# A change to a kernel

A Trainium2 kernel in raw Bass. Each change is traced through the code before it is run; then its result is given, and at the end why.

## The inputs

From the reference program:

~~~python
D_MODEL = 1024
BATCH = 1
SEQ = 256
DEPTH = 1
DEC_BATCH = 8
DEC_SEQ = 1
PAST_LEN = 2048
PAGE_SIZE = 128
D_CONV = D_MODEL
CONV_W = 3
D_SSM = D_MODEL
SSM_H = 16
SSM_GROUPS = D_SSM // SSM_H
STATE_N = 64
DT_MIN = 0.001
DT_MAX = 0.1
N_EXPERTS = 64
TOP_K = 8
N_ROUTE_GROUPS = 8
TOPK_GROUPS = 4
D_EXPERT = 256
D_SHARED = 256
ROUTED_SCALE = 2.5
LN_EPS = 1e-5
ALPHA = (2.0 * DEPTH) ** 0.25
BETA = (8.0 * DEPTH) ** -0.25
D_IN = 3 * D_CONV + D_SSM + 2 * D_MODEL
kernel_name = "hybrid_shortconv_s5_moe_decode_step"
F32 = jnp.float32
~~~

The reference program's inputs, by name, type and shape:

~~~text
x_prompt: float32 [1, 256, 1024]
x_sample: float32 [8, 1, 1024]
state_conv: float32 [1, 8, 2, 1024]
state_ssm_re: float32 [1, 8, 64, 64]
state_ssm_im: float32 [1, 8, 64, 64]
w_in: float32 [1, 1024, 6144]
b_in: float32 [1, 6144]
conv_w: float32 [1, 3, 1024]
w_conv_out: float32 [1, 1024, 1024]
a_re: float32 [1, 64, 64]
a_im: float32 [1, 64, 64]
log_dt: float32 [1, 64]
ssm_b_re: float32 [1, 64, 64, 16]
ssm_b_im: float32 [1, 64, 64, 16]
ssm_c_re: float32 [1, 64, 16, 64]
ssm_c_im: float32 [1, 64, 16, 64]
ssm_d: float32 [1, 1024]
w_glu: float32 [1, 1024, 1024]
b_glu: float32 [1, 1024]
w_ssm_out: float32 [1, 1024, 1024]
w_o: float32 [1, 1024, 1024]
ln1_g: float32 [1, 1024]
ln1_b: float32 [1, 1024]
w_router: float32 [1, 1024, 64]
router_bias: float32 [1, 64]
w_gate: float32 [1, 64, 1024, 256]
w_up: float32 [1, 64, 1024, 256]
w_down: float32 [1, 64, 256, 1024]
ws_gate: float32 [1, 1024, 256]
ws_up: float32 [1, 1024, 256]
ws_down: float32 [1, 256, 1024]
ln2_g: float32 [1, 1024]
ln2_b: float32 [1, 1024]
~~~

## The kernel

This version passes the check below. Parts that the changes do not touch are left out, as marked.

~~~python
from contextlib import ExitStack
import numpy as np
import concourse.bass as bass
from concourse import mybir
ALU = mybir.AluOpType
ACT = mybir.ActivationFunctionType
AX = mybir.AxisListType
F32 = mybir.dt.float32
I32 = mybir.dt.int32
BF16 = mybir.dt.bfloat16
P = 128
D = 1024
KC = D // P
LP = 256
NS = 8
T = LP + NS
G, H, N = 64, 16, 64
NT = G * N // P
PB = P // 32
SEG = 64
NSEG = LP // SEG
SS = NS // NSEG
ROW = SEG + SS
HC = KC // 2
E = 64
F = 256
FC = F // P
TOPK, RG, TOPG = 8, 8, 4
EG = E // RG
ROUTED_SCALE = 2.5
EPS = 1e-5
ALPHA = 2.0 ** 0.25
TC = 3
US, CG, XC, BG, GA, GB, CONV, GLU, SSM, OUT = (i * KC for i in range(10))
STRIPS = 10 * KC
RING = 4
UNIT = 2
UNITS = NT // UNIT
TURN_AT = 5
X_FROM = CG + 3
Y_AFTER = [34, 35, 37, 38, 40, 41, 43, 44]
V_BIN = 0
V_BGLU = V_BIN + 6 * KC
V_CW = V_BGLU + KC
V_D = V_CW + 3 * KC
V_LN = V_D + KC
V_ARE = V_LN + 4 * KC
V_AIM = V_ARE + NT
V_LDT = V_AIM + NT
V_RB = V_LDT + NT
NV = V_RB + E
EXP_C = [1.0 / 5040, 1.0 / 720, 1.0 / 120, 1.0 / 24, 1.0 / 6, 0.5, 1.0, 1.0]
LN2_HI, LN2_LO = 0.693359375, -2.12194440e-4
PI2_A, PI2_B, PI2_C = 6.28125, 1.9350051879882812e-03, 3.0199159819567e-07
MAGIC = 12582912.0
GONE = -1e30
class Steps:
    def __init__(self, eng, sem):
        self.eng, self.sem, self.n = eng, sem, 0
    def did(self, ins):
        ins.then_inc(self.sem, 1)
        self.n += 1
        return self.n
    def settle(self):
        self.eng.wait_ge(self.sem, self.n)
def build(nc, x_t, w_front, vecs, b_sm, c_sm, h0, conv_state, w_router, w_gu, w_dn,
          o_y, o_conv_p, o_conv_s, o_ssm_p, o_ssm_s):
    with ExitStack() as ctx:
        def sb(name, shape, dt=F32):
            return ctx.enter_context(nc.sbuf_tensor(name, shape, dt))
        def sem(name):
            return ctx.enter_context(nc.semaphore(name))
        def carve(flat, *shapes):
            at, out = 0, []
            for shape in shapes:
                n = int(np.prod(shape))
                names = "abcd"[:len(shape)]
                v = flat[:, at:at + n].rearrange(f"p ({' '.join(names)}) -> p {' '.join(names)}", **{m: k for m, k in zip(names, shape)})
                out.append(v)
                at += n
            assert at <= flat.shape[1], (at, flat.shape)
            return out
        SL = 64
        SLOTS = 4
        PAIRS = E // 2
        BIG = float(1 << 20)
        GU_BANK = 0
        SUM_BANKS = (1, 7, 4, 5)
        SUMS = len(SUM_BANKS)
        MEAN_BANK, SQUARE_BANK = (4, 4), (7, 3)
        SHARED_BANKS = (7, 4, 5, 1)
        LAST_BANKS = (2, 3, 6, 1, 7, 0, 5, 2)
        vec = sb("vec", [P, NV])
        ident = sb("ident", [P, P])
        ones = sb("ones", [P, P])
        tri = sb("tri", [P, P])
        tri16 = sb("tri16", [P, P], BF16)
        ones16 = sb("ones16", [P, P], BF16)
        mu = sb("mu", [P, 3, T])
        sml = sb("sml", [P, 24, NT])
        cst = sb("cst", [P, KC, 2, NS])
        rounds = sb("rounds", [P, 2], I32)
# ... lines 103 to 114 left out
        xt, prod, cosT, sinT, decay, cS, h0s = carve(
            high[:], (2, NSEG, NT, ROW), (2, 4, UNIT * LP), (NT, SEG), (NT, SEG), (NT, ROW), (2, NT, 32), (2, NT, NS))
        x_rows, xg, y_flat = carve(low[:], (2, D), (2, KC, P), (2 * D,))
        y_terms, = carve(y_flat.bitcast(BF16)[:, 0:3 * D], (3, D))
        _, hT = carve(sml[:].rearrange("p a t -> p (a t)"), (64,), (FC, T))
        sil, wts = carve(mu[:].rearrange("p a t -> p (a t)"), (FC, T), (TC, E))
        hT_sl, h_sl, sil_sl = carve(mu[:].rearrange("p a t -> p (a t)"), (FC, 2 * SL), (F,), (F,))
        gu_ring, dn_ring, y_rest, _, gu_4 = carve(high[:], (SLOTS, KC, 2 * F), (SLOTS, FC, D), (D,), (64,), (KC, 2 * F))
        wr = y_rest[:, 0:KC * E].rearrange("p (k e) -> p k e", k=KC)
        xrow = [y_flat[:, 0:D], y_flat[:, D:2 * D], y_rest]
        scores, rt, top8, cmp, before, scores_t = carve(
            xg.rearrange("p u k s -> p (u k s)"),
            (TC, E), (4, TC, E), (TC, RG, 8), (TC, RG, RG), (RG, RG), (TC * P,))
        gu_5, = carve(ring[:].rearrange("p s k m -> p (s k m)"), (KC, 2 * F))
        dn_4, = carve(bgb[:].rearrange("p k t -> p (k t)"), (FC, D))
        dn_5, = carve(us[:].rearrange("p k t -> p (k t)"), (FC, D))
        dn_6, = carve(cgb[:].rearrange("p k t -> p (k t)"), (FC, D))
        SLOT_PAIRS = ((4, 5), (0, 1), (2, 3))
        gu = [gu_ring[:, i] for i in range(SLOTS)] + [gu_4, gu_5]
        dn = [dn_ring[:, i] for i in range(SLOTS)] + [dn_4, dn_5, dn_6]
        val_flat, pos, s_flat, iota, pk_flat, small, group, token_no, sw_flat = carve(
            xT[:].rearrange("p k t -> p (k t)"), (TC * E * 3,), (TC, E), (2 * TC * SL,), (SL,), (TC * E,), (64,), (3, TC, RG), (T,), (T,))
        val, = carve(val_flat.bitcast(BF16), (TC, E, 2, 3))
        S, = carve(s_flat.bitcast(BF16), (2, TC, 2 * SL))
        sw, = carve(sw_flat.bitcast(BF16), (2, T))
        pk, = carve(pk_flat.bitcast(BF16), (TC, E))
        wr_g = y_flat[:, D:D + KC * E].rearrange("p (k e) -> p k e", k=KC)
        logits_t = y_flat[:, D + KC * E:D + KC * E + T]
        meta, dest, gain = carve(sml[:].rearrange("p a t -> p (a t)"), (2, 2), (2, 1), (2, 1))
        r_, x1, sq = xcb[:], cgb[:], us[:]
        acc = xcb[:]
        tok = [P, P, NS]
        x_dram = nc.dram_tensor("x_rows_dram", [T, D], F32, kind="Internal").ap()
        tokid = small[:, 0:TC]
        router_bias = sml[0:E, 23, 0:1]
        psum = ctx.enter_context(nc.psum_tensor("banks", [P, 8, 512], F32))
        Y_BANK = (4, 7)
        s_vec, s_x, s_b, s_c, s_h0, s_cst = (sem(n) for n in ("vec_loaded", "x_loaded", "b_loaded", "c_loaded", "h0_loaded", "cst_loaded"))
        slot_loaded = [sem(f"slot{i}_loaded") for i in range(RING)]
        strips_done = sem("strips_done")
        bank_free = [sem(f"bank{i}_free") for i in range(2)]
        ident_ready = sem("ident_ready")
        before_ready = sem("before_ready")
        tri_ready = sem("tri_ready")
        acc_ready = sem("acc_ready")
        weights_ready = sem("weights_ready")
        weights_out = sem("weights_out")
        weights_read = sem("weights_read")
        scores_cleared = sem("scores_cleared")
        pool_own = sem("pool_own")
# ... lines 165 to 191 left out
        std_ready = sem("std_ready")
        x1_ready = sem("x1_ready")
        logits_ready = sem("logits_ready")
        scores_ready = sem("scores_ready")
        gained = sem("router_gained")
        bias_out = sem("router_bias_out")
        bias_ready = sem("router_bias_ready")
        logits_scaled = sem("logits_scaled")
        scores_turned = sem("scores_turned")
        x1_scaled = sem("x1_scaled")
        y_scaled = sem("y_scaled")
        router_loaded = sem("router_loaded")
        xrow_turned = sem("xrow_turned")
        xrow_ready = sem("xrow_ready")
        rows_stored = sem("rows_stored")
        picks_ready = sem("picks_ready")
# ... lines 208 to 214 left out
        shared_dn = sem("shared_dn")
        shared_used = sem("shared_used")
        gu_in = [[sem(f"gu_slot{i}_half{h}_loaded") for h in range(2)] for i in range(6)]
        dn_in = [sem(f"dn_slot{i}_loaded") for i in range(7)]
        dve_idx = sem("dve_idx")
        shifted = sem("positions_shifted")
        select_ready = sem("select_ready")
        selected = sem("selected")
        idx_ready = sem("idx_ready")
        gathered = [sem(f"gathered{i}") for i in range(2)]
        turned = sem("turned")
        xg_ready = sem("xg_ready")
        gu_done = sem("gu_done")
        silu_done = sem("silu_done")
        hx_ready = sem("hx_ready")
        dn_done = sem("dn_done")
        gain_ready = sem("gain_ready")
        first_term = sem("first_term_ready")
        rest_ready = sem("rest_ready")
        second_term = sem("second_term_ready")
        y_split = sem("y_split")
        rows_moved = sem("rows_moved")
        h_turned = sem("h_turned")
        hT_ready = sem("hT_ready")
        numbers_ready = sem("token_numbers_ready")
# ... lines 240 to 244 left out
        def over_segments(table, k):
            return table[:, UNIT * k:UNIT * k + UNIT].rearrange("p (o t) s -> p o t s", o=1).broadcast_to([P, NSEG, UNIT, SEG])
        def by_segments(ap):
            return ap.rearrange("p t (g s) -> p g t s", s=SEG)
        def half_prod(k, i):
            return prod[:, k % 2, i].rearrange("p (g t s) -> p g t s", t=UNIT, s=SEG)
        def with_sine(c, u, r):
            return prod[:, c % 2, 2 * u + r].rearrange("p (g t s) -> p g t s", t=UNIT, s=SEG)
        def prompt_part(r, k):
            return xt[:, r, :, UNIT * k:UNIT * k + UNIT, 0:SEG]
        def samples(ap):
            return ap.rearrange("p t (g i) -> p g t i", i=SS)
        with nc.Block() as block:
            PER_TURN = 6
            TURNS = (PAIRS - 2) // PER_TURN
            MORE = (6, 5, 5, 6)
            MOST = TURNS + sum(MORE)
            assert 2 + PER_TURN * TURNS == PAIRS and len(MORE) == T // SL
            def n_turns(eng):
                eng.wait_ge(lists_ready, 1)
                return eng.value_load(rounds[0:1, 0:1], min_val=TURNS, max_val=MOST)
            @block.sync
            def _(sp):
                sp.dma_start(vec[:], vecs).then_inc(s_vec, 16)
                sp.dma_start(xT[:], x_t).then_inc(s_x, 16)
                sp.dma_start(ring[:, 0], w_front[0]).then_inc(slot_loaded[0], 16)
# ... lines 271 to 276 left out
                def load_gu(s, w):
                    for h in range(2):
                        sp.dma_start(gu[s][:, HC * h:HC * h + HC], w[:, HC * 2 * F * h:HC * 2 * F * (h + 1)]).then_inc(gu_in[s][h], 16)
                parts = [("gu", 2, 0), ("dn", 2, 0), ("gu", 3, 1), ("dn", 3, 1), ("gu", 0, 4), ("dn", 4, 2), ("gu", 4, 2), ("dn", 5, 3), ("gu", E, 3)]
                for n in range(RING, STRIPS):
# ... lines 282 to 288 left out
                    if n == GLU + 2:
                        sp.wait_ge(fin_ready, 4)
                        sp.dma_start(o_ssm_p, sml[:, 18:20]).then_inc(ssm_stored, 16)
                        sp.dma_start(o_ssm_s, h0s).then_inc(ssm_stored, 16)
                        sp.wait_ge(y_ready_ssm, KC)
                        sp.dma_start(wr, w_router).then_inc(router_loaded, 16)
                    if n > GLU + 2 and n % 2 == 0 and parts:
                        kind, e, s = parts.pop(0)
# ... lines 297 to 303 left out
                load_gu(5, w_gu[1])
                sp.dma_start(dn[4], w_dn[0]).then_inc(dn_in[4], 16)
                sp.wait_ge(stat_out, 2)
                sp.dma_start(dn[5], w_dn[1]).then_inc(dn_in[5], 16)
                for c in range(TC):
                    sp.wait_ge(xrow_ready, c + 1)
                    sp.dma_start(x_dram[c * P:c * P + tok[c]], xrow[c][0:tok[c]]).then_inc(rows_stored, 16)
                sp.wait_ge(shared_gu, 2 * FC)
                load_gu(3, w_gu[5])
                sp.wait_ge(acc_ready, KC)
                sp.dma_start(dn[6], w_dn[E]).then_inc(dn_in[6], 16)
                def refill(it, slots, experts):
                    sp.wait_ge(gu_done, it + 1)
                    for h in range(2):
                        for s, e in zip(slots, experts):
                            sp.dma_start(gu[s][:, HC * h:HC * h + HC], w_gu[bass.ds(e, 1), :, HC * 2 * F * h:HC * 2 * F * (h + 1)].rearrange("o p f -> (o p) f")).then_inc(gu_in[s][h], 16)
                    sp.wait_ge(dn_done, it + 1)
                    for s, e in zip(slots, experts):
                        sp.dma_start(dn[s], w_dn[bass.ds(e, 1)].rearrange("o p f -> (o p) f")).then_inc(dn_in[s], 16)
                sp.wait_ge(lists_ready, 1)
                refills = sp.value_load(rounds[0:1, 1:2], min_val=TURNS - 1, max_val=MOST - 1)
                for it in range(5):
                    refill(it, SLOT_PAIRS[it % 3], [2 * it + 6, 2 * it + 7])
                with sp.Fori(0, refills) as q:
                    for k in range(5, 5 + PER_TURN):
                        refill(q * PER_TURN + k, SLOT_PAIRS[k % 3], [(q * (2 * PER_TURN) + (2 * k + 6 + j)) % E for j in range(2)])
                for h in range(KC // 2):
                    sp.wait_ge(y_ready, 2 * h + 2)
                    sp.dma_start(o_y[:, 2 * h:2 * h + 2], x1[:, 2 * h:2 * h + 2]).then_inc(stored, 16)
                sp.wait_ge(conv_stored, 16 * 3)
                sp.wait_ge(ssm_stored, 16 * 2)
                sp.wait_ge(stored, 16 * (KC // 2))
            @block.gpsimd
            def _(pool):
# ... lines 338 to 340 left out
                st.settle()
                pool.affine_select(out=ident[:], in_=ones[:], pattern=[[-1, P]], compare_op=ALU.is_equal,
                                   fill=0.0, base=0, channel_multiplier=1).then_inc(ident_ready, 1)
                pool.affine_select(out=tri[:], in_=ones[:], pattern=[[1, P]], compare_op=ALU.is_gt,
# ... lines 345 to 358 left out
                for k in range(KC):
                    pool.tensor_scalar(wr_g[:, k], wr[:, k], vec[:, V_LN + k:V_LN + k + 1], None, ALU.mult).then_inc(gained, 1)
                pool.wait_ge(strips_done, STRIPS)
                pool.affine_select(out=before, in_=ones[:, 0:RG * RG].rearrange("p (g h) -> p g h", g=RG), pattern=[[1, RG], [-1, RG]],
                                   compare_op=ALU.is_gt, fill=0.0, base=0, channel_multiplier=0).then_inc(before_ready, 1)
                pool.memset(x_rows, 0.0).then_inc(gathers_cleared, 1)
# ... lines 365 to 372 left out
                def gather(u):
                    pool.sem_inc(rows_moved, 1)
                    pool.indirect_dma_start(x_rows[:, u], None, x_dram, bass.IndirectOffsetOnAxis(ap=idx[:, u:u + 1], axis=0),
                                            bounds_check=last_x, oob_is_err=False).then_inc(gathered[u], 16)
# ... lines 377 to 380 left out
                def gather_next(it, u):
                    pool.wait_ge(idx_ready, it + 3)
                    pool.wait_ge(turned, it + 1)
                    gather(u)
# ... lines 385 to 388 left out
            def _(act):
                act.wait_ge(before_ready, 1)
                act.activation(tri16[:], tri[:], ACT.Copy).then_inc(tri_ready, 1)
                act.wait_ge(angles_ready, 1)
                act.activation(sml[:, 8:10], sml[:, 8:10], ACT.Sin).then_inc(sines_ready, 1)
                act.wait_ge(s_vec, 16)
                def projected(n, out, func):
                    act.wait_ge(strips_done, n + 1)
                    act.activation(out[:, n % KC], psum[:, 5 + n % 2, 0:T], func,
                                   bias=vec[:, V_BIN + n:V_BIN + n + 1]).then_inc(bank_free[n % 2], 1)
                for n in range(US, TURN_AT):
                    projected(n, us, ACT.Identity)
                act.wait_ge(bt_turned, 1)
                for r in range(2):
                    act.activation(bT[:, r].rearrange("p (a c) s -> p a (c s)", a=2), psum[:, 2 * r:2 * r + 2, :], ACT.Copy).then_inc(bt_ready, 1)
                for n in range(TURN_AT, CG):
                    projected(n, us, ACT.Identity)
# ... lines 406 to 411 left out
                for n in range(GA, GB):
                    projected(n, gab, ACT.Sigmoid)
                for n in range(GB, CONV):
                    projected(n, gbb, ACT.Sigmoid)
                act.wait_ge(y_used, KC)
                act.activation(us[:], us[:], ACT.Gelu_apprx_tanh).then_inc(z_ready, 1)
                for n in range(GLU, SSM):
                    act.wait_ge(strips_done, n + 1)
                    act.activation(xcb[:, n % KC], psum[:, 5 + n % 2, 0:T], ACT.Sigmoid,
                                   bias=vec[:, V_BGLU + n % KC:V_BGLU + n % KC + 1]).then_inc(bank_free[n % 2], 1)
                def squares(nth, src):
                    for n in range(KC):
                        act.wait_ge(centered, nth * KC + n + 1)
                        act.activation(sq[:, n], src[:, n], ACT.Square).then_inc(squared, 1)
                    act.wait_ge(var_ready, nth + 1)
                    act.activation(mu[:, 1], mu[:, 0], ACT.Abs_reciprocal_sqrt).then_inc(std_ready, 1)
                squares(0, r_)
                act.activation(sml[0:1, 22, 0:1], ones[0:1, 0:1], ACT.Sigmoid)
                act.wait_ge(bias_out, 1)
                act.activation(router_bias, psum[0:E, 1, 0:1], ACT.Copy).then_inc(bias_ready, 1)
                act.wait_ge(scores_cleared, 1)
                act.wait_ge(bias_ready, 1)
                act.wait_ge(logits_scaled, 1)
                act.activation(scores_t[0:E, 0:T], logits_t[0:E], ACT.Sigmoid, bias=router_bias).then_inc(scores_ready, 1)
                for n in range(KC):
                    act.wait_ge(x1_scaled, n + 1)
                    act.activation(x1[:, n], x1[:, n], ACT.Identity, bias=vec[:, V_LN + KC + n:V_LN + KC + n + 1]).then_inc(x1_ready, 1)
                for c in range(TC):
                    act.wait_ge(xrow_turned, c + 1)
                    act.activation(xrow[c][0:tok[c]], psum[0:tok[c], 2 * (c % 2):2 * (c % 2) + 2].rearrange("p b f -> p (b f)"), ACT.Copy).then_inc(xrow_ready, 1)
                act.wait_ge(logits_ready, 1)
                for n in range(KC):
                    act.wait_ge(x1_ready, n + 1)
                    act.activation(acc[:, n], x1[:, n], ACT.Copy, scale=ALPHA).then_inc(acc_ready, 1)
                turns = n_turns(act)
                def rows_in(u, it):
                    act.wait_ge(turned, it)
                    act.activation(xg[:, u].rearrange("p (b k) s -> p b (k s)", b=2), psum[:, 2:4], ACT.Copy).then_inc(xg_ready, 1)
                rows_in(0, 1)
                for f in range(FC):
                    act.wait_ge(shared_gu, f + 1)
                    act.activation(sil[:, f], psum[:, SHARED_BANKS[f], 0:T], ACT.Silu).then_inc(shared_silu, 1)
                def visit(it, u, first=False, last=False):
                    act.wait_ge(gu_done, it + 1)
                    if first:
                        act.wait_ge(shared_h, FC)
                    else:
                        act.wait_ge(hx_ready, it)
                    act.activation(sil_sl, psum[:, GU_BANK, 0:F], ACT.Silu).then_inc(silu_done, 1)
                    act.wait_ge(h_turned, it + 1)
                    act.activation(hT_sl.rearrange("p f s -> p (f s)"), psum[:, GU_BANK, 0:FC * 2 * SL], ACT.Copy).then_inc(hT_ready, 1)
                    if not last:
                        rows_in(1 - u, it + 2)
                    act.wait_ge(dn_done, it + 1)
                    act.wait_ge(gain_ready, it + 1)
                    act.activation(y_terms[:, 0], psum[:, 4:6].rearrange("p b f -> p (b f)"), ACT.Copy, scale=gain[:, u]).then_inc(first_term, 1)
                    act.wait_ge(rest_ready, it + 1)
                    act.activation(y_terms[:, 1], y_rest, ACT.Copy).then_inc(second_term, 1)
                visit(0, 0, first=True)
                with act.Fori(0, turns) as q:
                    for k in range(1, 1 + PER_TURN):
# ... lines 473 to 475 left out
                for n in range(KC):
                    act.wait_ge(y_scaled, n + 1)
                    act.activation(x1[:, n], x1[:, n], ACT.Identity, bias=vec[:, V_LN + 3 * KC + n:V_LN + 3 * KC + n + 1]).then_inc(y_ready, 1)
            @block.vector
            def _(dve):
                st = Steps(dve, dve_own)
                def do(ins):
                    st.did(ins)
                    st.settle()
                V = vec
                a_re, a_im, ldt = (V[:, c:c + NT] for c in (V_ARE, V_AIM, V_LDT))
                S_ = [sml[:, i] for i in range(24)]
                dt_, ard, aid, mag, lr, li, fr, fi = S_[0:8]
                sin_, cos_, t0, t1, t2, t3 = S_[8:14]
                def exp(out, x):
                    do(dve.tensor_scalar(t0, x, 1.4426950408889634, MAGIC, ALU.mult, ALU.add))
                    do(dve.tensor_scalar(t0, t0, -MAGIC, None, ALU.add))
                    do(dve.tensor_scalar(t0, t0, -126.0, 127.0, ALU.max, ALU.min))
                    do(dve.scalar_tensor_tensor(t1, t0, -LN2_HI, x, ALU.mult, ALU.add))
                    do(dve.scalar_tensor_tensor(t1, t0, -LN2_LO, t1, ALU.mult, ALU.add))
                    do(dve.tensor_scalar(t2, t1, EXP_C[0], None, ALU.mult))
                    for c in EXP_C[1:-1]:
                        do(dve.scalar_tensor_tensor(t2, t2, c, t1, ALU.add, ALU.mult))
                    do(dve.tensor_scalar(t3.bitcast(I32), t0, 127.0, 8388608.0, ALU.add, ALU.mult))
                    do(dve.scalar_tensor_tensor(out, t2, EXP_C[-1], t3, ALU.add, ALU.mult))
# ... lines 501 to 531 left out
                def wide(v, m):
                    return v.rearrange("p (t o) -> p t o", o=1).broadcast_to([P, NT, m])
# ... lines 534 to 591 left out
                def decays():
                    do(dve.tensor_copy(decay, wide(mag, ROW)))
                    st.did(dve.memset(decay[:, :, 0:1], 0.0))
                    do(dve.memset(decay[:, :, SEG:ROW], 0.0))
# ... lines 596 to 627 left out
                def turned_forward(k):
                    ct, sn = over_segments(cosT, k), over_segments(sinT, k)
                    g_re, g_im = prompt_part(0, k), prompt_part(1, k)
                    c = UNIT * k // PB
                    u = k % (PB // UNIT)
                    st.did(dve.tensor_tensor(with_sine(c, u, 0), g_im, sn, ALU.mult))
                    do(dve.tensor_tensor(with_sine(c, u, 1), g_re, sn, ALU.mult))
                    dve.tensor_tensor(g_re, g_re, ct, ALU.mult)
                    dve.tensor_tensor(g_im, g_im, ct, ALU.mult).then_inc(rot_done, 1)
                def skip_added(c):
                    dve.wait_ge(y_ready_ssm, c + 1)
                    y = psum[:, Y_BANK[c % 2], 0:T].rearrange("p (g s) -> p g s", s=ROW)
                    u_p = us[:, c, 0:LP].rearrange("p (g s) -> p g s", s=SEG)
                    u_s = us[:, c, LP:T].rearrange("p (g i) -> p g i", i=SS)
                    skip = V[:, V_D + c:V_D + c + 1]
                    dve.scalar_tensor_tensor(u_p, u_p, skip, y[:, :, 0:SEG], ALU.mult, ALU.add)
                    dve.scalar_tensor_tensor(u_s, u_s, skip, y[:, :, SEG:ROW], ALU.mult, ALU.add).then_inc(y_used, 1)
# ... lines 645 to 650 left out
                    def cw(k, n):
                        return V[:, V_CW + k * KC + n:V_CW + k * KC + n + 1]
# ... lines 653 to 696 left out
                def norm(nth, src, meanwhile=None):
                    dve.wait_ge(stat_out, 2 * nth + 1)
                    for n in range(KC):
                        dve.scalar_tensor_tensor(src[:, n], psum[:, MEAN_BANK[nth], 0:T], -1.0 / D, src[:, n], ALU.mult, ALU.add).then_inc(centered, 1)
                    if meanwhile is not None:
                        meanwhile()
                    dve.wait_ge(centered, KC * (nth + 1))
                    dve.wait_ge(stat_out, 2 * nth + 2)
                    do(dve.tensor_scalar(mu[:, 0], psum[:, SQUARE_BANK[nth], 0:T], 1.0 / D, EPS, ALU.mult, ALU.add))
                    dve.sem_inc(var_ready, 1)
                    dve.wait_ge(std_ready, nth + 1)
                    do(dve.scalar_tensor_tensor(mu[:, 2], mu[:, 1], -0.5, mu[:, 0], ALU.mult, ALU.mult))
                    do(dve.tensor_tensor(mu[:, 2], mu[:, 2], mu[:, 1], ALU.mult))
                    do(dve.scalar_tensor_tensor(mu[:, 0], mu[:, 2], 1.5, mu[:, 1], ALU.add, ALU.mult))
                biased, masked, left, picked = (rt[:, i] for i in range(4))
                gs, rank, cnt = (group[:, i] for i in range(3))
                total, cm, over = small[:, 30:33], small[:, 33:34], small[:, 34:38]
                def constants():
                    dve.memset(scores_t, 0.5).then_inc(scores_cleared, 1)
                    dve.wait_ge(iotas_ready, 2)
                    st.did(dve.memset(pk, 0.0))
                    st.did(dve.tensor_copy(val[:, :, :, 1, 0], tokid[:, 0:1].rearrange("p (c o) -> p c o", o=1).broadcast_to([P, TC, E])))
                    st.did(dve.memset(val[:, :, :, 1, 2], 0.0))
                    for c in range(TC):
                        st.did(dve.memset(val[:, c, :, 1, 1], float(P * c)))
                norm(0, r_, meanwhile=constants)
                dve.wait_ge(logits_ready, 1)
                dve.tensor_tensor(logits_t[0:E], psum[0:E, 0, 0:T], mu[0:E, 0], ALU.mult).then_inc(logits_scaled, 1)
                for n in range(KC):
                    dve.scalar_tensor_tensor(x1[:, n], r_[:, n], vec[:, V_LN + n:V_LN + n + 1], mu[:, 0], ALU.mult, ALU.mult).then_inc(x1_scaled, 1)
                dve.wait_ge(scores_turned, 1)
                scores_in = psum[:, 5, 0:TC * E].rearrange("p (c e) -> p c e", c=TC)
                rb = vec[:, V_RB:V_RB + E].rearrange("p (o e) -> p o e", o=1).broadcast_to([P, TC, E])
                st.did(dve.tensor_copy(scores, scores_in))
                do(dve.tensor_tensor(biased, scores_in, rb, ALU.add))
                for c in range(TC):
                    for g in range(RG):
                        st.did(dve.max(top8[:, c, g], biased[:, c, g * EG:g * EG + EG]))
                st.settle()
                dve.wait_ge(before_ready, 2)
                do(dve.tensor_tensor(gs, top8[:, :, :, 0], top8[:, :, :, 1], ALU.add))
                me = gs.rearrange("p c (g o) -> p c g o", o=1).broadcast_to([P, TC, RG, RG])
                other = gs.rearrange("p c (o g) -> p c o g", o=1).broadcast_to([P, TC, RG, RG])
                earlier = before.rearrange("p (o g) h -> p o g h", o=1).broadcast_to([P, TC, RG, RG])
                do(dve.tensor_tensor(cmp, other, me, ALU.is_equal))
                do(dve.tensor_tensor(cmp, cmp, earlier, ALU.mult))
# ... lines 743 to 746 left out
                do(dve.tensor_scalar(rank, rank, float(TOPG), GONE, ALU.is_ge, ALU.mult))
                gm = rank.rearrange("p c (g o) -> p c g o", o=1).broadcast_to([P, TC, RG, EG])
                do(dve.tensor_tensor(masked.rearrange("p c (g e) -> p c g e", g=RG), biased.rearrange("p c (g e) -> p c g e", g=RG), gm, ALU.add))
                for c in range(TC):
                    st.did(dve.max(top8[:, c, 0], masked[:, c]))
# ... lines 752 to 768 left out
                def select(u, pair, nth):
                    p2 = pos[:, :, bass.ds(pair * 2, 2)]
                    dve.tensor_tensor(S[:, u].rearrange("p c (j s) -> p c j s", j=2),
                                      iota.rearrange("p (c j s) -> p c j s", c=1, j=1).broadcast_to([P, TC, 2, SL]),
                                      p2.rearrange("p c (j s) -> p c j s", s=1).broadcast_to([P, TC, 2, SL]), ALU.is_equal).then_inc(select_ready, 1)
                    dve.wait_ge(select_ready, nth)
                    dve.tensor_scalar(p2, p2, -float(SL), None, ALU.add).then_inc(shifted, 1)
                def number(u, base):
                    dve.wait_ge(dve_idx, base + 2)
                    dve.tensor_scalar(dest[:, u], meta[:, u, 1:2], 0.0, BIG, ALU.is_equal, ALU.mult).then_inc(dve_idx, 1)
                    dve.wait_ge(dve_idx, base + 3)
                    dve.scalar_tensor_tensor(idx[:, u:u + 1], meta[:, u, 1:2], -1.0, dest[:, u], ALU.add, ALU.add).then_inc(idx_ready, 1)
                def indices(u, base):
                    for j in range(2):
                        h = slice(SL * j, SL * j + SL)
                        dve.tensor_reduce(meta[h, u], psum[h, 6, 6 * j:6 * j + 6].rearrange("p (q v) -> p q v", q=2), AX.X, ALU.add).then_inc(dve_idx, 1)
                    number(u, base)
# ... lines 786 to 819 left out
                dve.sem_inc(added, 1)
                def add(n, first, bank):
                    dve.wait_ge(combined, first + (n + 1))
                    dve.tensor_tensor(acc[:, n], acc[:, n], psum[:, bank, 0:T], ALU.add).then_inc(added, 1)
                def visit(it, u, before=None, last=False):
# ... lines 825 to 862 left out
                for n in range(KC):
                    dve.scalar_tensor_tensor(x1[:, n], acc[:, n], vec[:, V_LN + 2 * KC + n:V_LN + 2 * KC + n + 1], mu[:, 0], ALU.mult, ALU.mult).then_inc(y_scaled, 1)
            @block.tensor
            def _(pe):
                pe.wait_ge(s_x, 16)
                def strip(n, rhs, rhs_ready=None, between=None):
                    pe.wait_ge(slot_loaded[n % RING], 16 * (n // RING + 1))
                    if n >= 2:
                        pe.wait_ge(bank_free[n % 2], n // 2)
                    for k in range(KC):
                        if rhs_ready is not None:
                            pe.wait_ge(rhs_ready, k + 1)
                        ins = pe.matmul(psum[:, 5 + n % 2, 0:T], ring[:, n % RING, k], rhs[:, k], start=(k == 0), stop=(k == KC - 1))
                        if k == KC - 1:
                            ins.then_inc(strips_done, 1)
                        if between is not None:
                            between(k)
                def state_inputs(k, r):
                    c = UNIT * k // PB
                    if k % 2 == 0 and r == 0:
                        pe.wait_ge(bank_free[c % 2], c // 2 + 1)
                    if k:
                        pe.wait_ge(bx_used, 2 * (k - 1) + r + 1)
                    for j in range(UNIT):
                        i = (UNIT * k + j) % PB
                        rows = slice(32 * i, 32 * i + 32)
                        ins = pe.matmul(psum[:, 2 * r + j, 0:T], bT[rows, r, c, :], us[rows, c, :], start=True, stop=True)
                    ins.then_inc(bx_ready, 1)
# ... lines 891 to 904 left out
                for n in range(US, CG):
                    if n == TURN_AT:
                        pe.wait_ge(ident_ready, 1)
                        pe.wait_ge(bb_ready, 1)
                        for r in range(2):
                            for c in range(KC):
                                ins = pe.transpose(psum[:, 2 * r + c // 4, (c % 4) * P:(c % 4) * P + P],
                                                   bb[:, r, PB * c:PB * c + PB].rearrange("p t c -> p (t c)"), ident[:])
                        ins.then_inc(bt_turned, 1)
                    strip(n, xT)
                for n in range(CG, CONV):
                    def inputs_between(k, n=n):
                        if k % 2:
                            half = (n - X_FROM) * 4 + k // 2
                            state_inputs(half // 2, half % 2)
                    if n == X_FROM:
                        pe.wait_ge(bt_ready, 2)
# ... lines 922 to 934 left out
                def column_sum(k, src, bank):
                    return pe.matmul(psum[:, bank, 0:T], ones[:], src[:, k], start=(k == 0), stop=(k == KC - 1))
                def sum_residual(k):
                    pe.wait_ge(bank_free[(OUT + k) % 2], (OUT + k) // 2 + 1)
                    return column_sum(k, r_, MEAN_BANK[0])
                for n in range(OUT, STRIPS):
                    strip(n, bgb, rhs_ready=m_ready if n == OUT else None)
                    if n > OUT:
                        sum_residual(n - 1 - OUT)
                sum_residual(KC - 1).then_inc(stat_out, 1)
                def sum_squares(nth):
                    for k in range(KC):
                        pe.wait_ge(squared, nth * KC + k + 1)
                        ins = column_sum(k, sq, SQUARE_BANK[nth])
                    ins.then_inc(stat_out, 1)
                pe.wait_ge(router_loaded, 16)
                for k in range(KC):
                    ins = pe.matmul(psum[0:E, 1, 0:1], wr[:, k], vec[:, V_LN + KC + k:V_LN + KC + k + 1], start=(k == 0), stop=(k == KC - 1))
                ins.then_inc(bias_out, 1)
                sum_squares(0)
                pe.wait_ge(gained, KC)
                for k in range(KC):
                    ins = pe.matmul(psum[0:E, 0, 0:T], wr_g[:, k], r_[:, k], start=(k == 0), stop=(k == KC - 1))
                ins.then_inc(logits_ready, 1)
                def turn_scores():
                    pe.wait_ge(scores_ready, 1)
                    for c in range(TC):
                        ins = pe.transpose(psum[:, 5, c * E:c * E + E], scores_t[0:E, c * P:c * P + P], ident[0:E, 0:E])
                    ins.then_inc(scores_turned, 1)
                def shared_in(f, half):
                    for k in range(half * HC, half * HC + HC):
                        ins = pe.matmul(psum[:, SHARED_BANKS[f], 0:T], gu[3][:, k, f * P:f * P + P], x1[:, k], start=(k == 0), stop=(k == KC - 1))
                    if half:
                        ins.then_inc(shared_gu, 1)
                turn_scores()
                for c in range(TC):
                    if c == 2:
                        pe.wait_ge(xrow_ready, 1)
                    for k in range(KC):
                        if c == 0:
                            pe.wait_ge(x1_ready, k + 1)
                        ins = pe.transpose(psum[0:tok[c], 2 * (c % 2) + k // 4, (k % 4) * P:(k % 4) * P + P], x1[:, k, c * P:c * P + tok[c]], ident[:])
                    ins.then_inc(xrow_turned, 1)
                for h in range(2):
                    pe.wait_ge(gu_in[3][h], 16)
                for f, half in ((0, 0), (0, 1), (1, 0)):
                    shared_in(f, half)
                pe.wait_ge(tri_ready, 1)
                pe.wait_ge(picks_ready, 1)
                for c in range(TC + 1):
                    for b in range(min(c + 1, TC)):
                        ins = pe.matmul(psum[:, 6, c * E:c * E + E], tri16[:] if b == c else ones16[:], pk[:, b], start=(b == 0), stop=(b == min(c, TC - 1)))
                ins.then_inc(counted, 1)
                def select_part(u, q, out):
                    for c in range(TC):
                        ins = pe.matmul(psum[:, 6, 0:6], S[:, u, c], val[:, c, u * 2:u * 2 + 2, q], start=(c == 0), stop=(c == TC - 1))
                    ins.then_inc(out, 1)
                def select(u, pair):
                    for c in range(TC):
                        ins = pe.matmul(psum[:, 6, 0:12], S[:, u, c], val[:, c, bass.ds(pair * 2, 2)].rearrange("p e q v -> p (e q v)"), start=(c == 0), stop=(c == TC - 1))
                    ins.then_inc(selected, 1)
                def turn(u):
                    for k in range(KC):
                        ins = pe.transpose(psum[:, 2 + k // 4, (k % 4) * P:(k % 4) * P + P], x_rows[:, u, k * P:k * P + P], ident[:])
                    ins.then_inc(turned, 1)
                shared_in(1, 1)
                pe.wait_ge(select_ready, 1)
                select_part(0, 1, selected)
                shared_in(2, 0)
                pe.wait_ge(select_ready, 2)
                pe.wait_ge(idx_ready, 1)
                select_part(1, 1, selected)
                shared_in(2, 1)
                pe.wait_ge(xrow_ready, TC)
                shared_in(3, 0)
                pe.wait_ge(gathered[0], 16)
                turn(0)
                pe.wait_ge(weights_ready, 1)
                pe.wait_ge(idx_ready, 2)
                select_part(0, 0, weights_out)
                shared_in(3, 1)
                pe.wait_ge(weights_read, 2)
                select_part(1, 0, weights_out)
                turns = n_turns(pe)
                def combine_chunk(n, u, bank, shared=False):
                    for term in range(3):
                        ins = pe.matmul(psum[:, bank, 0:T], y_terms[:, term, n * P:n * P + P], sw[:, u], start=(term == 0 and not shared), stop=(term == 2))
                    ins.then_inc(combined, 1)
                def combine(u, first):
                    for n in range(KC):
                        if n >= SUMS:
                            pe.wait_ge(added, first + (n - SUMS + 2))
                        combine_chunk(n, u, SUM_BANKS[n % SUMS])
                def shared_down(n):
                    for f in range(FC):
                        pe.matmul(psum[:, LAST_BANKS[n], 0:T], dn[6][:, f, n * P:n * P + P], hT[:, f], start=(f == 0), stop=False)
                def visit(it, u, slots, loaded, before=None, gathers=None):
                    pe.wait_ge(xg_ready, it + 1)
                    for k in range(KC):
                        for j in range(2):
                            if k % HC == 0:
                                pe.wait_ge(gu_in[slots[j]][k // HC], loaded + (16 if slots[j] == 3 else 0))
                            ins = pe.matmul(psum[SL * j:SL * j + SL, GU_BANK, :], xg[:, u, k, SL * j:SL * j + SL], gu[slots[j]][:, k],
                                            start=(k == 0), stop=(k == KC - 1))
                    ins.then_inc(gu_done, 1)
                    if before is not None:
                        pe.wait_ge(y_split, it)
                        pe.wait_ge(sw_ready, it)
                        combine(1 - u, before)
                    pe.wait_ge(hx_ready, it + 1)
                    for f in range(FC):
                        ins = pe.transpose(psum[:, GU_BANK, f * P:f * P + P], h_sl[:, f * P:f * P + P], ident[:])
                    ins.then_inc(h_turned, 1)
                    if gathers is not None:
                        pe.wait_ge(gathered[1 - u], gathers)
                        turn(1 - u)
                        pe.wait_ge(select_ready, it + 3)
# ... lines 1052 to 1079 left out
                def sum_of_layer(k):
                    pe.wait_ge(added, last + (k + 2))
                    return column_sum(k, acc, MEAN_BANK[1])
                for n in range(2, 6):
                    shared_down(n)
# ... lines 1085 to 1098 left out
def kernel(x_prompt, x_sample, state_conv, state_ssm_re, state_ssm_im,
# ... lines 1100 to 1105 left out
    def a(x):
        return np.asarray(x)
    def chunks(v):
        return np.moveaxis(a(v).reshape(v.shape[:-1] + (KC, P)), -1, 0)
    def strips(w):
        return a(w).reshape(KC, P, -1, P).transpose(2, 1, 0, 3)
    def by_state(v):
        v = a(v).reshape(v.shape[:-2] + (NT, P))
        return np.moveaxis(v, -1, 0)
# ... lines 1115 to 1135 left out
    def experts_in(g, u, n):
        w = np.concatenate([a(g).reshape(n, KC, P, F), a(u).reshape(n, KC, P, F)], axis=3)
        return w.transpose(0, 2, 1, 3).reshape(n, P, KC * 2 * F)
    def experts_out(w, n):
        return a(w).reshape(n, FC, P, D).transpose(0, 2, 1, 3).reshape(n, P, FC * D)
# ... lines 1141 to 1155 left out
    for name in arrays:
        arrays[name] = np.ascontiguousarray(arrays[name])
        args[name] = nc.dram_tensor(name, arrays[name].shape, F32, kind="ExternalInput").ap()
    for name, shape in outs.items():
        args[name] = nc.dram_tensor(name, shape, F32, kind="ExternalOutput").ap()
# ... lines 1161 to 1171 left out
~~~

## The check

Each version is built for the chip and then run in the instruction-level simulator with its race detector on. The run must end, and the outputs must be finite and agree with the reference within bounds. A version can fail by a data race, a semaphore race, a deadlock, NaN or inf, wrong values, a read of memory that it has not written, or a refusal by the build. The simulator fills memory that was never written with NaN and refuses most reads of bytes that still belong to an earlier tile.

## Change 1, to the kernel above

~~~diff
--- before.py
+++ after.py
@@ -124,7 +124,7 @@
         xrow = [y_flat[:, 0:D], y_flat[:, D:2 * D], y_rest]
         scores, rt, top8, cmp, before, scores_t = carve(
             xg.rearrange("p u k s -> p (u k s)"),
-            (TC, E), (4, TC, E), (TC, RG, 8), (TC, RG, RG), (RG, RG), (TC * P,))
+            (TC, E), (4, TC, E), (TC, RG, 8), (TC, RG, RG), (RG, RG), (2 * P,))
         gu_5, = carve(ring[:].rearrange("p s k m -> p (s k m)"), (KC, 2 * F))
         dn_4, = carve(bgb[:].rearrange("p k t -> p (k t)"), (FC, D))
         dn_5, = carve(us[:].rearrange("p k t -> p (k t)"), (FC, D))
@@ -139,14 +139,15 @@
         sw, = carve(sw_flat.bitcast(BF16), (2, T))
         pk, = carve(pk_flat.bitcast(BF16), (TC, E))
         wr_g = y_flat[:, D:D + KC * E].rearrange("p (k e) -> p k e", k=KC)
-        logits_t = y_flat[:, D + KC * E:D + KC * E + T]
+        HT = T - P
+        logits_t = y_flat[:, D + KC * E:D + KC * E + HT]
         meta, dest, gain = carve(sml[:].rearrange("p a t -> p (a t)"), (2, 2), (2, 1), (2, 1))
         r_, x1, sq = xcb[:], cgb[:], us[:]
         acc = xcb[:]
         tok = [P, P, NS]
         x_dram = nc.dram_tensor("x_rows_dram", [T, D], F32, kind="Internal").ap()
         tokid = small[:, 0:TC]
-        router_bias = sml[0:E, 23, 0:1]
+        router_bias = sml[:, 23, 0:1]
         psum = ctx.enter_context(nc.psum_tensor("banks", [P, 8, 512], F32))
         Y_BANK = (4, 7)
         s_vec, s_x, s_b, s_c, s_h0, s_cst = (sem(n) for n in ("vec_loaded", "x_loaded", "b_loaded", "c_loaded", "h0_loaded", "cst_loaded"))
@@ -224,6 +225,7 @@
         gathered = [sem(f"gathered{i}") for i in range(2)]
         turned = sem("turned")
         xg_ready = sem("xg_ready")
+        gu_mid = sem("gu_first_half_done")
         gu_done = sem("gu_done")
         silu_done = sem("silu_done")
         hx_ready = sem("hx_ready")
@@ -313,8 +315,8 @@
                 sp.wait_ge(acc_ready, KC)
                 sp.dma_start(dn[6], w_dn[E]).then_inc(dn_in[6], 16)
                 def refill(it, slots, experts):
-                    sp.wait_ge(gu_done, it + 1)
-                    for h in range(2):
+                    for h, through in enumerate((gu_mid, gu_done)):
+                        sp.wait_ge(through, it + 1)
                         for s, e in zip(slots, experts):
                             sp.dma_start(gu[s][:, HC * h:HC * h + HC], w_gu[bass.ds(e, 1), :, HC * 2 * F * h:HC * 2 * F * (h + 1)].rearrange("o p f -> (o p) f")).then_inc(gu_in[s][h], 16)
                     sp.wait_ge(dn_done, it + 1)
@@ -428,11 +430,11 @@
                 squares(0, r_)
                 act.activation(sml[0:1, 22, 0:1], ones[0:1, 0:1], ACT.Sigmoid)
                 act.wait_ge(bias_out, 1)
-                act.activation(router_bias, psum[0:E, 1, 0:1], ACT.Copy).then_inc(bias_ready, 1)
+                act.activation(router_bias, psum[:, 1, 0:1], ACT.Copy).then_inc(bias_ready, 1)
                 act.wait_ge(scores_cleared, 1)
                 act.wait_ge(bias_ready, 1)
-                act.wait_ge(logits_scaled, 1)
-                act.activation(scores_t[0:E, 0:T], logits_t[0:E], ACT.Sigmoid, bias=router_bias).then_inc(scores_ready, 1)
+                act.wait_ge(logits_scaled, 2)
+                act.activation(scores_t[:, 0:HT], logits_t, ACT.Sigmoid, bias=router_bias).then_inc(scores_ready, 1)
                 for n in range(KC):
                     act.wait_ge(x1_scaled, n + 1)
                     act.activation(x1[:, n], x1[:, n], ACT.Identity, bias=vec[:, V_LN + KC + n:V_LN + KC + n + 1]).then_inc(x1_ready, 1)
@@ -721,7 +723,9 @@
                         st.did(dve.memset(val[:, c, :, 1, 1], float(P * c)))
                 norm(0, r_, meanwhile=constants)
                 dve.wait_ge(logits_ready, 1)
-                dve.tensor_tensor(logits_t[0:E], psum[0:E, 0, 0:T], mu[0:E, 0], ALU.mult).then_inc(logits_scaled, 1)
+                for half, tokens in enumerate((slice(0, HT), slice(P, T))):
+                    rows = slice(E * half, E * half + E)
+                    dve.tensor_tensor(logits_t[rows], psum[rows, 0, 0:HT], mu[rows, 0, tokens], ALU.mult).then_inc(logits_scaled, 1)
                 for n in range(KC):
                     dve.scalar_tensor_tensor(x1[:, n], r_[:, n], vec[:, V_LN + n:V_LN + n + 1], mu[:, 0], ALU.mult, ALU.mult).then_inc(x1_scaled, 1)
                 dve.wait_ge(scores_turned, 1)
@@ -949,36 +953,43 @@
                     ins.then_inc(stat_out, 1)
                 pe.wait_ge(router_loaded, 16)
                 for k in range(KC):
-                    ins = pe.matmul(psum[0:E, 1, 0:1], wr[:, k], vec[:, V_LN + KC + k:V_LN + KC + k + 1], start=(k == 0), stop=(k == KC - 1))
+                    for half in range(2):
+                        ins = pe.matmul(psum[E * half:E * half + E, 1, 0:1], wr[:, k], vec[:, V_LN + KC + k:V_LN + KC + k + 1], start=(k == 0), stop=(k == KC - 1))
                 ins.then_inc(bias_out, 1)
                 sum_squares(0)
                 pe.wait_ge(gained, KC)
                 for k in range(KC):
-                    ins = pe.matmul(psum[0:E, 0, 0:T], wr_g[:, k], r_[:, k], start=(k == 0), stop=(k == KC - 1))
+                    for half, tokens in enumerate((slice(0, HT), slice(P, T))):
+                        ins = pe.matmul(psum[E * half:E * half + E, 0, 0:HT], wr_g[:, k], r_[:, k, tokens], start=(k == 0), stop=(k == KC - 1))
                 ins.then_inc(logits_ready, 1)
                 def turn_scores():
                     pe.wait_ge(scores_ready, 1)
-                    for c in range(TC):
-                        ins = pe.transpose(psum[:, 5, c * E:c * E + E], scores_t[0:E, c * P:c * P + P], ident[0:E, 0:E])
+                    for c, (half, at) in enumerate(((0, 0), (1, 0), (1, P))):
+                        rows = slice(E * half, E * half + E)
+                        ins = pe.transpose(psum[:, 5, c * E:c * E + E], scores_t[rows, at:at + P], ident[rows, rows])
                     ins.then_inc(scores_turned, 1)
-                def shared_in(f, half):
-                    for k in range(half * HC, half * HC + HC):
+                def shared_in(f, first, end):
+                    for k in range(first, end):
                         ins = pe.matmul(psum[:, SHARED_BANKS[f], 0:T], gu[3][:, k, f * P:f * P + P], x1[:, k], start=(k == 0), stop=(k == KC - 1))
-                    if half:
+                    if end == KC:
                         ins.then_inc(shared_gu, 1)
+                def turn_x1(c, k):
+                    return pe.transpose(psum[0:tok[c], 2 * (c % 2) + k // 4, (k % 4) * P:(k % 4) * P + P], x1[:, k, c * P:c * P + tok[c]], ident[:])
                 turn_scores()
-                for c in range(TC):
-                    if c == 2:
-                        pe.wait_ge(xrow_ready, 1)
-                    for k in range(KC):
-                        if c == 0:
-                            pe.wait_ge(x1_ready, k + 1)
-                        ins = pe.transpose(psum[0:tok[c], 2 * (c % 2) + k // 4, (k % 4) * P:(k % 4) * P + P], x1[:, k, c * P:c * P + tok[c]], ident[:])
-                    ins.then_inc(xrow_turned, 1)
                 for h in range(2):
                     pe.wait_ge(gu_in[3][h], 16)
-                for f, half in ((0, 0), (0, 1), (1, 0)):
-                    shared_in(f, half)
+                for k in range(KC):
+                    pe.wait_ge(x1_ready, k + 1)
+                    for c in range(2):
+                        ins = turn_x1(c, k)
+                        if k == KC - 1:
+                            ins.then_inc(xrow_turned, 1)
+                    shared_in(0, k, k + 1)
+                shared_in(1, 0, HC)
+                pe.wait_ge(xrow_ready, 1)
+                for k in range(KC):
+                    ins = turn_x1(2, k)
+                ins.then_inc(xrow_turned, 1)
                 pe.wait_ge(tri_ready, 1)
                 pe.wait_ge(picks_ready, 1)
                 for c in range(TC + 1):
@@ -997,22 +1008,22 @@
                     for k in range(KC):
                         ins = pe.transpose(psum[:, 2 + k // 4, (k % 4) * P:(k % 4) * P + P], x_rows[:, u, k * P:k * P + P], ident[:])
                     ins.then_inc(turned, 1)
-                shared_in(1, 1)
+                shared_in(1, HC, KC)
                 pe.wait_ge(select_ready, 1)
                 select_part(0, 1, selected)
-                shared_in(2, 0)
+                shared_in(2, 0, HC)
                 pe.wait_ge(select_ready, 2)
                 pe.wait_ge(idx_ready, 1)
                 select_part(1, 1, selected)
-                shared_in(2, 1)
+                shared_in(2, HC, KC)
                 pe.wait_ge(xrow_ready, TC)
-                shared_in(3, 0)
+                shared_in(3, 0, HC)
                 pe.wait_ge(gathered[0], 16)
                 turn(0)
                 pe.wait_ge(weights_ready, 1)
                 pe.wait_ge(idx_ready, 2)
                 select_part(0, 0, weights_out)
-                shared_in(3, 1)
+                shared_in(3, HC, KC)
                 pe.wait_ge(weights_read, 2)
                 select_part(1, 0, weights_out)
                 turns = n_turns(pe)
@@ -1036,6 +1047,8 @@
                                 pe.wait_ge(gu_in[slots[j]][k // HC], loaded + (16 if slots[j] == 3 else 0))
                             ins = pe.matmul(psum[SL * j:SL * j + SL, GU_BANK, :], xg[:, u, k, SL * j:SL * j + SL], gu[slots[j]][:, k],
                                             start=(k == 0), stop=(k == KC - 1))
+                        if k == HC - 1:
+                            ins.then_inc(gu_mid, 1)
                     ins.then_inc(gu_done, 1)
                     if before is not None:
                         pe.wait_ge(y_split, it)
~~~

### Trace

1. The hunks in diff order.
 - `scores_t` shrinks from 384 to 256 columns in the `xg` carve.
 - `HT = T - P` = 136 is new. `logits_t` becomes 136 columns wide, and `router_bias` covers 128 partitions of `sml` row 23.
 - A new semaphore `gu_mid` is added.
 - `refill` waits on `gu_mid` for half 0 and `gu_done` for half 1.
 - The scalar engine reads `psum[:, 1, 0:1]`, waits `logits_scaled` at 2, and takes the sigmoid over `[128, 136]`.
 - The vector engine scales the logits in two halves of 64 partitions.
 - The tensor engine writes bias and logits twice, to partitions 0-63 and 64-127 of banks 1 and 0.
 - `turn_scores` reads rows 0-63 once and rows 64-127 twice, all into bank 5.
 - `shared_in` takes a k range. The `x1` transposes interleave with shared tile 0 over banks 0-3 and 7.
 - `visit` increments `gu_mid` at k = 3.

2. Carves. The `xg` view has 2·8·128 = 2048 columns. The new sum is 192+768+192+192+64+256 = 1664, and `before` keeps its offset because only the last member shrank. `logits_t` covers `y_flat` columns 1536 to 1671 of 2048, after `wr_g` (1024 to 1535). Both fit.

3. Do the halves name the right tokens? Half 0 uses `slice(0, 136)`, so tokens 0-135. Half 1 uses `slice(128, 264)`, so tokens 128-263. The three transposes read rows 0-63 columns 0-127 (tokens 0-127), rows 64-127 columns 0-127 (tokens 128-255), and rows 64-127 columns 128-255. In the last, columns 128-135 are tokens 256-263. The remainder is the 0.5 of `dve.memset(scores_t, 0.5)`, which covers all 128 partitions and 256 columns. `ident[rows, rows]` at 64 is the diagonal block there, hence an identity. The values agree with the old layout.

4. Bias and logits groups. For k = 0 both halves use `start=True`, on bank 1 and later on bank 0. Would the second clear the first's written bits? The Trainium skill's PSUM page says that the clear covers the bank times the 32-partition quadrants written. Half 0 owns quadrants 0-1 and half 1 owns 2-3, so the groups stay independent through k = 7. Both use K = 128, hence one row tile with different column tiles, which that page allows in one bank. `bias_out` and `logits_ready` sit on the final half-1 matmul, and matmuls complete in order.

5. Vector and scalar operands. For half 1, `logits_t[rows]`, `psum[rows, 0, 0:HT]` and `mu[rows, 0, tokens]` all start at partition 64, with one PSUM input and one SBUF input. `mu[:, 0]` is full height and settled by `do`. Both halves increment `logits_scaled`, and `act.wait_ge(logits_scaled, 2)` covers both. `router_bias` rows 64-127 are written by the widened copy, from bank 1 rows that the new matmuls fill, and `bias_ready` is awaited. Row 23 starts at 736 in `sml`, beyond the `hT` view, which ends at 592. Any earlier writers of that row could lie in omitted lines, so nothing is concluded about them.

6. `logits_t` is overlaid by `xrow[1]`. That write waits `xrow_turned` at 2, which the tensor engine reaches only after `scores_ready`, so the sigmoid has read its input. The `wr_g` reads precede it on the tensor engine too.

7. `x1` transposes and shared tile 0. At k = 0 the engine waits `x1_ready` 1, transposes to banks 0 and 2, and accumulates `shared_in(0, 0, 1)` in bank 7. At k = 4 the transposes use banks 1 and 3. At k = 7 each c increments `xrow_turned`, to 1 and then 2, and `shared_in(0, 7, 8)` increments `shared_gu` once. Bank 0's logits and bank 1's bias were read before `scores_ready`. Chunk 2 rewrites banks 0 and 1 after `pe.wait_ge(xrow_ready, 1)`. The scalar copy of chunk 1 reads banks 2 and 3, disjoint from those.

8. Could the earlier `gu_in[3]` wait deadlock? Its load is the ninth entry in `parts`. Even n from 60 to 78 gives ten opportunities, all before the sync engine's `xrow_ready` waits. The printed lines show no dependence on `x1`. Lines 297-303 are left out and are not judged.

9. `gu_mid`. At k = 3 the increment sits on the j = 1 matmul, after reads of k = 0..3 from both slots. `refill(0, (4, 5), ...)` then overwrites only `0:HC`. Half 1 still waits `gu_done`. The tensor engine has already awaited the old `gu_in[s][0]` value at k = 0, so the next 16 cannot meet that wait. A middle trip, it = 5 with slots (2, 3), has the same shape. In the last visits `gu_mid` rises without a waiter. No race appears.

10. Neighbours inside `turn_scores`. Formerly every transpose contracted over `scores_t[0:E]`, row tile 0. Now c = 0 has operands at partitions 0-63 and c = 1 has them at 64-127, both K = 64. Their outputs are `psum[:, 5, 0:64]` and `psum[:, 5, 64:128]`: the same bank and the same four quadrants. Is anything between them? The one wait, `pe.wait_ge(scores_ready, 1)`, precedes the loop, and only the final transpose increments `scores_turned`.

11. Does in-order completion close step 10? The Trainium skill's TensorE page says that matmuls in different row groups run concurrently, starting about 4 ns apart, while still ending in order. Its PSUM page says that different row tiles cannot access one PSUM bank at the same time, that software must synchronise them, and that two such writes into one bank and quadrant raise `PSUM_COLLISION`, from four fp32 columns upward. Each transpose here writes 64 columns. Disjoint columns do not help, since each bank in a partition is a single RAM. Queue order therefore does not close this one. The c = 1 to c = 2 pair shares a row tile and is fine.

12. By contrast `state_inputs`, which also uses partial row tiles, sends j = 0 and j = 1 to different banks and waits `bx_used` before reuse. The printed half-height expert matmuls use K = 128 with separate column tiles. The unordered pair in step 10 is new.

13. Weighing. Token mapping, accumulation bits, early refill and the transpose interleave all close on printed lines. The remaining fault is the unsynchronised pair of row tiles on bank 5, met once, midway through the run. No semaphore, shape or value fault precedes it. The doubt is whether the race detector treats tensor-engine queue order as enough for two writes to disjoint columns; if it does, the values come out right and the version passes. The forecast is a PSUM bank conflict at `turn_scores`, with considerable uncertainty.

Verdict before the run: it fails with a data race (chance of passing: 47 in 100).

### Result

The version failed with a data race.

~~~text
PsumBankConflict: PSUM bank conflict (core 0): PE WRITE(banks) and the earlier PE WRITE(banks) both use PSUM bank 5, partitions 0-31, and nothing orders them: the earlier instruction is PE instruction #897 and engine PE is only synchronized with PE instructions through #896. PSUM collision: two Tensor Engine matmuls from different row tiles (stationary operands at SBUF partitions 0 and 64, tiling mode 64x128) write the same PSUM bank quadrant (partitions 0-127 and 0-127) without ordering. The PE array runs different row tiles of one tiling mode concurrently; on trn2 this is NRT error 1004 (PSUM_COLLISION) at 4 or more fp32 columns per matmul and silently wrong sums at 1-2 columns.
Prior Instruction I-3718 :  PE Matmult wait:S[scores_ready]>=1 out=[dt.float32@banks_set+2560:[[4096, 128], [1, 64]]] in=[dt.float32@ident_set:[[128, 64], [1, 64]], dt.float32@low_set+3456:[[6144, 64], [1, 128]]] start_tensor_calc=True stop_tensor_calc=True is_transpose=True tile_size=(64, 128) tile_position=(0, 0) 
Current Instruction I-3719 :  PE Matmult out=[dt.float32@banks_set+2624:[[4096, 128], [1, 64]]] in=[dt.float32@ident_set+8256:[[128, 64], [1, 64]], dt.float32@low_set+396672:[[6144, 64], [1, 128]]] start_tensor_calc=True stop_tensor_calc=True is_transpose=True tile_size=(64, 128) tile_position=(64, 0) 
~~~

## Trying a fix

Step 10 already found this fault: I-3718 is the c = 0 transpose (position (0, 0)) and I-3719 the c = 1 one (position (64, 0)), both writing bank 5. A repair must complete the first before the second; a count on `scores_turned` does so and keeps the layout.

~~~diff
--- before.py
+++ after.py
@@ -729,5 +729,5 @@
                 for n in range(KC):
                     dve.scalar_tensor_tensor(x1[:, n], r_[:, n], vec[:, V_LN + n:V_LN + n + 1], mu[:, 0], ALU.mult, ALU.mult).then_inc(x1_scaled, 1)
-                dve.wait_ge(scores_turned, 1)
+                dve.wait_ge(scores_turned, 2)
                 scores_in = psum[:, 5, 0:TC * E].rearrange("p (c e) -> p c e", c=TC)
                 rb = vec[:, V_RB:V_RB + E].rearrange("p (o e) -> p o e", o=1).broadcast_to([P, TC, E])
@@ -968,4 +968,7 @@
                         rows = slice(E * half, E * half + E)
                         ins = pe.transpose(psum[:, 5, c * E:c * E + E], scores_t[rows, at:at + P], ident[rows, rows])
+                        if c == 0:
+                            ins.then_inc(scores_turned, 1)
+                            pe.wait_ge(scores_turned, 1)
                     ins.then_inc(scores_turned, 1)
                 def shared_in(f, first, end):
~~~

The wait sits between the two row tiles, and the c = 0 transpose itself raises the count, so its write has landed before c = 1 starts; c = 2 shares the row tile of c = 1. The vector engine now waits for 2, reached only at the last transpose. The second increment comes after the tensor engine's wait, so it is no semaphore race. What remains is a later fault hidden by this one, such as in the new `x1` interleave or `gu_mid`. Chance of passing: 87 in 100.

The patched version passed the check.

The run confirms that the wait closes the conflict and that no later fault stops the check; the patched version was not run on a chip. It cures the fault and gives up only the overlap of the c = 0 and c = 1 transposes. The cause's "A repair must complete the first before the second" is too strong: putting the two row tiles in different banks would also do. No other printed place needs mending.

## Why change 1 failed

The rule comes from the message and from the Trainium skill's PSUM page: different row tiles may not write one bank × quadrant at once, and disjoint columns do not help. The kernel before the change read `scores_t[0:E]` for every c, so one row tile and in-order completion protected bank 5. A chip would be harmed: the page gives error 1004 at four or more fp32 columns, and each transpose writes 64. That was not run on a chip here.

The trace in hindsight. The forecast was right. Steps 10 and 11 decided it, and they hold. The doubt in step 13, whether the detector accepts queue order for disjoint columns, is settled: it does not for different row tiles. Steps 5 and 8 left any earlier writers of row 23 and the omitted sync lines open. The patched version keeps the widened bias and the early `gu_in[3]` wait and passes, so neither fails the check; a chip run is not shown.

To carry over. When a change moves the operands of small-K transposes or matmuls to another start partition, check for every pair from different row tiles of one tiling mode, adjacent or not, that the outputs do not share a PSUM bank and 32-partition quadrant, or that a wait that covers the earlier one's completion or an explicit drain stands between them. Disjoint columns and in-order completion are not enough.
